# A change to a kernel

A Trainium2 kernel in Tile. Each change is traced through the code before it is run; then its result is given, and at the end why.

## The reference

~~~python
import numpy as np
def setup_inputs():
    m, k, n = 4096, 4096, 4096
    return {
        "a": np.random.randn(m, k).astype(np.float32),
        "b": np.random.randn(k, n).astype(np.float32),
        "alpha": np.float32(0.01),
    }
def reference(a: np.ndarray, b: np.ndarray, alpha: np.float32) -> np.ndarray:
    x = np.matmul(a, b)
    return np.where(x > 0, x, alpha * x)
import numpy as _np_drawn
_drawn = setup_inputs
def setup_inputs():
    _np_drawn.random.seed(242238721)
    return _drawn()
~~~

## The kernel

This version passes the check below. Parts that the changes do not touch are left out, as marked.

~~~python
from contextlib import ExitStack
import concourse.bass as bass
import concourse.tile as tile
from concourse import mybir
from concourse._compat import with_exitstack
from concourse.masks import make_identity
P = 128
DT = mybir.dt.float16
BF16 = mybir.dt.bfloat16
FP32 = mybir.dt.float32
U32 = mybir.dt.uint32
SQUARE = mybir.ActivationFunctionType.Square
I32 = mybir.dt.int32
ADD = mybir.AluOpType.add
SUB = mybir.AluOpType.subtract
MULT = mybir.AluOpType.mult
MAX = mybir.AluOpType.max
MIN = mybir.AluOpType.min
LE = mybir.AluOpType.is_le
GE = mybir.AluOpType.is_ge
X = mybir.AxisListType.X
XY = mybir.AxisListType.XY
KC = 8
KW = KC * P
KU = 4
RUNS = [2, 1]
NT = 512
MT = 4
RM = MT * P
TURNS = [[0], [0, 1], [1, 2, 3], [2, 3]]
CACHED = 2
LAST = 1
OTHERS = (0, 3)
KEPT_T = {CACHED: 1, 0: 2, 3: 2}
EVEN = 4.0
GREATEST = 1e7
LEAST = 1.0
@with_exitstack
def kernel_body(
    ctx: ExitStack,
    tc: tile.TileContext,
    a: bass.AP,
    b: bass.AP,
    alpha,
    out: bass.AP,
):
    nc = tc.nc
    M, K = a.shape
    K2, N = b.shape
    assert K == K2 == KU * KW
    alpha = float(alpha)
    G = M // (2 * RM)
    J = N // (2 * NT)
    small_pool = ctx.enter_context(tc.tile_pool(name="small", bufs=1))
    a_pool = ctx.enter_context(tc.tile_pool(name="ablk", bufs=2))
    x_pool = ctx.enter_context(tc.tile_pool(name="x", bufs=3))
    b_pool = ctx.enter_context(tc.tile_pool(name="bblk", bufs=2))
    a16_pool = ctx.enter_context(tc.tile_pool(name="a16", bufs=3))
    c_pool = ctx.enter_context(tc.tile_pool(name="c", bufs=2))
    dram_pool = ctx.enter_context(tc.tile_pool(name="kept", bufs=1, space=bass.MemoryType.DRAM))
    psum_pool = ctx.enter_context(tc.tile_pool(name="psum", bufs=1, space=bass.MemoryType.PSUM))
    ident = small_pool.tile([P, P], DT, name="ident")
    make_identity(nc, ident)
    ctx.enter_context(tc.manual_schedule())
    w = small_pool.tile([P, NT], DT, name="w")
    nc.vector.memset(w, 0.0)
    x = small_pool.tile([P, 8], FP32, name="x")
    nc.vector.memset(x, 0.0)
    b_two = [x_pool.tile([P, KC // 2, 2 * NT], FP32, name="b_in", tag="x") for _ in range(2)]
    b_in = [b_two[c // 4][:, c % 4, :] for c in range(KC)]
    a_in = x_pool.tile([P, MT, KW], FP32, name="a_in", tag="x")
    per = KC // RUNS[0]
    src = b[:per * P, :2 * NT].rearrange("(p c) n -> p c n", p=P)
    half = per * P // 2
    nc.sync.dma_start(a_in[:, 0, :half], a[:P, :half])
    nc.scalar.dma_start(a_in[:, 0, half:2 * half], a[:P, half:2 * half])
    nc.scalar.dma_start(b_in[0][:, :NT], src[:, 0, :NT])
    nc.sync.dma_start(b_in[0][:, NT:], src[:, 0, NT:])
    nc.scalar.activation(x, x, SQUARE)
    wp = psum_pool.tile([P, NT], FP32, name="wp", tag="ps3")
    for _ in range(11):
        nc.tensor.matmul(wp, w[:, :P], w, start=True, stop=True)
    at = {}
    bt = {}
    def new_a(g, h, u):
        if (g, h, u) not in at:
            tag = f"a{h + 1}{u // 2 + 1}"
            at[g, h, u] = a_pool.tile([P, KC // 2, RM, 2], DT, name=tag, tag=tag)
        return at[g, h, u]
    def new_b(j, u, nt):
        if (j, u, nt) not in bt:
            tag = f"b{u // 2 + 1}{nt + 1}"
            bt[j, u, nt] = b_pool.tile([P, KC, NT], DT, name=tag, tag=tag)
        return bt[j, u, nt]
    def load_a(row, k0, kw, tiles, to, dt=DT):
        kc = kw // P
        held = []
        def fetch():
            a16 = a16_pool.tile([P, 4 * tiles, kw // 4], dt, name="a16")
            for q in range(4):
                src = a[row:row + tiles * P, k0 + q * kw // 4:k0 + (q + 1) * kw // 4]
                nc.gpsimd.dma_start(a16[32 * q:32 * q + 32], src.rearrange("(g i) w -> i g w", i=32))
            held.append(a16)
        def turn(t0=0, t1=tiles):
            parts = to(t0, t1)
            n = kc // 2 // len(parts)
            src = (held[0][:, 4 * t0:4 * t1, :].rearrange("p g w -> p (g w)").bitcast(U32)
                   .rearrange("p (g j c) -> p g c j", j=32, c=kc // 2))
            for i, part in enumerate(parts):
                nc.vector.transpose(
                    part.rearrange("p c m e -> p c (m e)").bitcast(U32)
                    .rearrange("p c (g i) -> p g c i", i=32),
                    src[:, :, i * n:(i + 1) * n, :],
                )
        turn.held = held
        return fetch, turn
    def pieces_a(g, h, u, urgent=False):
        if u >= 2 or g:
            return [whole_half(g, h, mt, u // 2) for mt in range(MT) if u % 2 == 0]
        tiles = 2 * RUNS[u]
        kw = KW // RUNS[u]
        def piece(mt, tiles, r):
            def to(t0, t1):
                rows = slice((mt + t0) * P, (mt + t1) * P)
                return [new_a(g, h, u)[:, r * kw // P // 2:(r + 1) * kw // P // 2, rows, :]]
            row = ((g * 2 + h) * MT + mt) * P
            return load_a(row, u * KW + r * kw, kw, tiles, to)
# ... lines 128 to 131 left out
    def whole_half(g, h, mt, half):
        def to(t0, t1):
            rows = slice((mt + t0) * P, (mt + t1) * P)
            return [new_a(g, h, 2 * half + k)[:, :, rows, :] for k in range(2)]
        return load_a(((g * 2 + h) * MT + mt) * P, half * 2 * KW, 2 * KW, 1, to)
    def rows_of(mat, u, c, wide, whole):
        if u >= 2 or whole:
            per = 2 * KC
            k0 = u // 2 * 2 * KW
            c += u % 2 * KC
        else:
            per = KC // RUNS[u]
            k0 = u * KW + c // per * per * P
        return mat[k0:k0 + per * P, :].rearrange("(p c) n -> p c n", p=P)[:, c % per:c % per + wide, :]
    def b_rows(j, u, c, wide, nt=None, whole=False):
        n0 = j * 2 * NT + (nt or 0) * NT
        return rows_of(b[:, n0:n0 + (2 * NT if nt is None else NT)], u, c, wide, whole)
    def load_b(j, u, c, wide, nt):
        nc.gpsimd.dma_start(new_b(j, u, nt)[:, c:c + wide, :], b_rows(j, u, c, wide, nt))
    def place(g, h, mt, j, nt):
        row = ((g * 2 + h) * MT + mt) * P
        col = (j * 2 + nt) * NT
        return out[row:row + P, col:col + NT]
    def places(g, h, mt, j, nt):
        row = ((g * 2 + h) * MT + mt) * P
        col = (j * 2 + nt) * NT
        return out[row:row + 2 * P, col:col + NT].rearrange("(m p) n -> p m n", p=P)
    def plain(t):
        return t.rearrange("p c m e -> p (c m e)").rearrange("p (c m) -> p c m", c=KC)
    def a_cols(t, c, mt, is_plain=False):
        rows = slice(mt * P, (mt + 1) * P)
        return plain(t)[:, c, rows] if is_plain else t[:, c // 2, rows, c % 2]
    def new_bank(i):
        return psum_pool.tile([P, NT], FP32, name="ps", tag=f"ps{i}")
    stats = small_pool.tile([P, 3, 2, 16], FP32, name="stats")
# ... lines 167 to 169 left out
    class Measure:
        def __init__(self, which, parts, pairs, room=None):
            self.which, self.parts, self.pairs, self.room = which, parts, pairs, room
            self.held = []
        def place(self, n):
            if self.room is not None:
                return self.room[n] if isinstance(self.room, list) else self.room[:, n]
            return a16_pool.tile([P, 2048], BF16, name="sq", tag="a16")
        def square(self, n):
            to = self.place(n)
            nc.scalar.activation(to, self.parts[n], SQUARE)
            self.held.append(to)
        def begin(self):
            for n in range(3):
                self.square(n)
        def end(self):
            total, *more = self.held[:3]
            nc.vector.tensor_add(total, total, more[0])
            if len(self.held) == 3:
                self.square(3)
            nc.vector.tensor_add(total, total, more[1])
            nc.vector.tensor_add(total, total, self.held[3])
            fold(self.which, total, self.place(2), self.pairs)
    def fold(which, total, turned, pairs, weight=1.0):
        n = 1024
        nc.vector.tensor_add(total[:, :n], total[:, :n], total[:, n:2 * n])
        if not pairs:
            n = 512
            nc.vector.tensor_add(total[:, :n], total[:, :n], total[:, n:2 * n])
        nc.vector.transpose(turned[:, :n].bitcast(U32), total[:, :n].bitcast(U32))
        r = small_pool.tile([P, 16], FP32, name="r")
# ... lines 201 to 210 left out
    class MeasureFirst(Measure):
        def end(self):
            for pairs, n in ((False, 0), (True, 2)):
                if n:
                    self.square(3)
                total = self.held[n]
                nc.vector.tensor_add(total, total, self.held[n + 1])
                fold(self.which, total, self.held[n + 1], pairs, 2.0)
    def halves(t):
        t = t.rearrange("p x y -> p (x y)") if len(t.shape) == 3 else t.rearrange("p c m e -> p (c m e)")
        return [t[:, :2048], t[:, 2048:]]
    def mm(ps, h, u, mt, nt, c, first, last):
        nc.tensor.matmul(
            ps, a_cols(at[0, h, u], c, mt, (h, u) == (0, 0)), bt[0, u, nt][:, c, :],
            start=first, stop=last,
        )
# ... lines 227 to 235 left out
    for i, (_, h, u, _, _) in enumerate(steps):
        made = pieces_a(0, h, u, i == 1) if i else []
        more = []
        if u not in seen:
            more = [lambda u=u, c=c, nt=nt: load_b(0, u, c, 2, nt)
                    for c in range(0, KC, 2) for nt in range(2)]
# ... lines 242 to 249 left out
    def leaky(t):
        nc.vector.scalar_tensor_tensor(t, t, alpha, t, op0=MULT, op1=MAX if alpha <= 1 else MIN)
    def spill(t, h, mt, banks):
        for nt in range(2):
            kept = part[h][:, mt, nt * NT:(nt + 1) * NT]
            if t == 0:
                if nt:
                    nc.vector.tensor_copy(kept, banks[mt, nt])
                else:
                    nc.scalar.copy(kept, banks[mt, nt])
            else:
                nc.vector.tensor_add(kept, banks[mt, nt], kept)
    def leave_first(h, mt):
        kept = part[h][:, mt, :]
        leaky(kept)
        row = (h * MT + mt) * P
        if h == 0:
            nc.sync.dma_start(out[row:row + P, :2 * NT], kept)
        else:
            stores.append((out[row:row + P, :2 * NT], kept))
    runs = RUNS[0]
    rw = per * P
    a_rounded = a_pool.tile([P, MT, KW], DT, name="a_rounded", tag="a22")
# ... lines 273 to 275 left out
    for what, i, *more in order:
        if what == "a":
# ... lines 278 to 280 left out
            if (i, r) != (0, 0):
                nc.sync.dma_start(a_in[:, i:i + tiles, k], src)
        elif i:
            nc.sync.dma_start(b_in[i], b_rows(0, 0, i, 1)[:, 0, :])
    a0 = new_a(0, 0, 0)
    both = []
    def round_a(i, r, tiles):
        k = slice(r * rw, (r + 1) * rw)
        nc.vector.tensor_copy(a_rounded[:, i:i + tiles, k], a_in[:, i:i + tiles, k])
    def turn_a(i, r, tiles):
# ... lines 291 to 294 left out
        else:
            tag = "ps7" if r else f"ps{4 + i}"
            turned = psum_pool.tile([P, per, 2 if r else 1, P], DT, name="turned", tag=tag)
# ... lines 298 to 311 left out
    def round_b(i):
        for nt, copy in ((0, nc.scalar.copy), (1, nc.vector.tensor_copy)):
            copy(new_b(0, 0, nt)[:, i, :], b_in[i][:, nt * NT:(nt + 1) * NT])
    there = {"a": [], "b": []}
    waiting = []
    late = []
    banks = {}
    open_bank = {"late": False}
    def mm0(mt, c, nt, stop=False):
        if (mt, nt) == (MT - 1, 1) and not open_bank["late"]:
            late.append(c)
            return
        started = (mt, nt) in banks
        if not started:
            banks[mt, nt] = new_bank(2 * mt + nt)
        mm(banks[mt, nt], 0, 0, mt, nt, c, not started, stop)
    def work(keep=0):
        now = waiting[:len(waiting) - keep]
        del waiting[:len(now)]
        for nt in range(2):
            for mt, c in now:
                mm0(mt, c, nt)
    def ahead(n):
        return next(m for m in range(len(order) - n) if order[n + 1 + m][0] == "b")
# ... lines 336 to 358 left out
    room = x_pool.tile([P, 4, KC // 2 * RM], BF16, name="room", tag="x")
    part[0] = x_pool.tile([P, MT, 2 * NT], FP32, name="part", tag="x")
    for fetch in fetches[1]:
        fetch()
    for nt in range(2):
# ... lines 364 to 374 left out
    c_rooms = [c_pool.tile([P, 2048], BF16, name="sq", tag=f"c{n % 2}") for n in range(4)]
    first_columns = [
        Measure(1, halves(bt[0, 0, nt]) + halves(bt[0, 1, nt]), False, places)
        for nt, places in enumerate((room, c_rooms))]
    for i in range(1, len(steps)):
        t, h, u, first, last = steps[i]
        head = 0 if not new[i] else KC // 2 if last else KC
        groups = [([(mt, c) for c in range(head) for mt in range(MT)], None)]
        if i == 4:
# ... lines 384 to 398 left out
        if first:
            banks = {(mt, nt): new_bank(2 * mt + nt) for mt in range(MT) for nt in range(2)}
            if h not in part:
                part[h] = x_pool.tile([P, MT, 2 * NT], FP32, name="part", tag="x")
        for g, (todo, leaves) in enumerate(groups):
            for mt, c in todo:
                for nt in range(2):
                    mm(banks[mt, nt], h, u, mt, nt, c, first and c == 0, last and c == KC - 1)
            if i == 5 and g > 1:
                spill(t, h, leaves, banks)
            for piece, turn in enumerate(following):
                if where[piece] == g:
                    turn()
            if leaves is not None and (i != 5 or g == 1):
                spill(t, h, leaves, banks)
            if leaves is not None and t and i != 5:
                leave_first(h, leaves)
        if i == 3:
            for m in first_columns:
                m.begin()
        if i == 4:
            for m in first_columns:
                m.end()
        if i == 5:
            for mt in range(MT):
                leave_first(h, mt)
        if i == 5:
            first_measure = Measure(0, halves(at[0, 1, 0]) + halves(at[0, 1, 1]), True, room)
            first_measure.begin()
            last_columns = [
                Measure(1, halves(bt[0, 2, nt]) + halves(bt[0, 3, nt]), False, places)
                for nt, places in enumerate((room, c_rooms))]
            for n in range(4):
                last_columns[1].square(n)
        if i == 6:
            first_measure.end()
            for n in range(4):
                last_columns[0].square(n)
    last_columns[0].end()
    kept = dram_pool.tile([2, KU * KW, NT], DT, name="kept")
    kept_t = {(name, j): dram_pool.tile([2, P, KC * NT], DT, name=f"kept_{name}_{j}")
              for name in ("t3", "t2") for j in KEPT_T}
    kept_half = {j: dram_pool.tile([2, 2, P, KC * NT], DT, name=f"kept_half{j}") for j in (LAST, *OTHERS)}
    regions = [(0, j) for j in range(1, J)]
    regions += [(g, j) for g in range(1, G) for j in ([2, 0, 3, 1] if g < G - 1 else [2, 0, 1, 3])]
    def fetch_b(i, quads, ks):
        if i >= len(regions):
            return
        for half, nt in quads:
            for k in ks:
                fetch_unit(i, 2 * half + k, nt)
    def move_t(name, j, t, k, out, queue=nc.sync):
        ends = kept_t[name, j][k], t.rearrange("p c n -> p (c n)")
        queue.dma_start(*(ends if out else ends[::-1]))
    def fetch_unit(i, u, nt, later=False):
        g, j = regions[i]
        half = u // 2
        t = b_pool.tile([P, KC, NT], DT, name="b", tag=f"b{half + 1}{nt + 1}")
        have_b[i, u, nt] = t
        if later:
            nc.vector.memset(t[:, :1, :1], 0.0)
        if g > KEPT_T.get(j, G) and (half, nt) == (0, 1):
            move_t("t3", j, t, u, False)
        elif g and j == CACHED:
            nc.sync.dma_start(t, rows_of(kept[nt], u, 0, KC, True))
        elif half and (g and j == LAST or g > 1 and j in OTHERS):
            nc.sync.dma_start(t.rearrange("p c n -> p (c n)"), kept_half[j][u - 2, nt])
        else:
            for c in range(0, KC, 4):
                nc.gpsimd.dma_start(t[:, c:c + 4, :], b_rows(j, u, c, 4, nt, g > 0))
            if j == CACHED:
                wide = KC // (RUNS + [1, 1])[u]
                for c in range(0, KC, wide):
                    nc.sync.dma_start(rows_of(kept[nt], u, c, wide, False), t[:, c:c + wide, :])
    have_b = {(0, u, nt): bt[1, u, nt] for u in range(2) for nt in range(2)}
    s = {}
    whole_s = {}
    first_a = at[0, 0, 0]
    def flat(t):
        if t is first_a:
            return plain(t).rearrange("p (c e) m -> p c m e", e=2)
        return t.rearrange("p c m e -> p (c m e)")
    def like(t, other):
        return t if other is first_a else t.rearrange("p c m e -> p (c m e)")
    def a_sum(to, x0, x1, op):
        if x0 is first_a or x1 is first_a:
            f = lambda t: flat(t) if t is first_a else t
        else:
            f = flat
        nc.vector.tensor_tensor(f(to), f(x0), f(x1), op)
    def new_s(g, name):
        t = whole_s[g, name] = x_pool.tile([P, 2, KC // 2, RM, 2], DT, name=name, tag="x")
        for k in range(2):
            s[g, name, k] = t[:, k]
        return t
    def sum_a(g, name):
        blk = lambda h, half, k: at[g, h, 2 * half + k]
        if name != "s3" and (g, name, 0) not in s:
            new_s(g, name)
        for k in range(2):
            if name == "s1":
                a_sum(s[g, "s1", k], blk(1, 0, k), blk(1, 1, k), ADD)
            elif name == "s2":
                a_sum(s[g, "s2", k], s[g, "s1", k], blk(0, 0, k), SUB)
            elif name == "s3":
                s[g, "s3", k] = blk(1, 0, k)
                a_sum(s[g, "s3", k], blk(0, 0, k), blk(1, 0, k), SUB)
            else:
                a_sum(s[g, "s4", k], blk(0, 1, k), s[g, "s2", k], SUB)
    def operand(g, name, k):
        if name[0] == "s":
            return s[g, name, k]
        return at[g, int(name[1]) - 1, 2 * (int(name[2]) - 1) + k]
    def b_sum(to, x0, x1, op):
        f = lambda t: t.rearrange("p c n -> p (c n)")
        nc.vector.tensor_tensor(f(to), f(x0), f(x1), op)
    def measure(i, which, x, y):
        if which:
            tiles = [have_b[i, 2 * x + k, y] for k in ((1, 0) if regions[i][0] else (0, 1))]
        else:
            tiles = [at[regions[i][0], x, 2 * y + k] for k in range(2)]
        parts = halves(tiles[0]) + halves(tiles[1])
        if tiles[0] is first_a:
            return MeasureFirst(which, parts, None)
        return Measure(which, parts, not which)
    junk = small_pool.tile([P, NT], BF16, name="junk")
    rows_made = []
    def square_rows(piece, n, to):
        for q in range(4):
            nc.scalar.activation(junk, piece[:, q, :], SQUARE, accum_out=to[:, 4 * n + q:4 * n + q + 1])
    def note_rows(but=0):
        while len(rows_made) > but:
            r = rows_made.pop(0)
            for n, op in enumerate((MAX, MIN, ADD)):
                nc.vector.tensor_tensor(stats[:, n, 0], stats[:, n, 0], r, op)
    def judge(line):
        ends = small_pool.tile([P, 3, 2], FP32, name="ends")
        for n, op in enumerate((MAX, MIN, ADD)):
            nc.vector.tensor_reduce(ends[:, n], stats[:, n], axis=X, op=op)
        lines = dram_pool.tile([P, 6], FP32, name="lines")
        nc.sync.dma_start(lines, ends.rearrange("p n w -> p (n w)"))
        nc.sync.dma_start(line, lines.rearrange("p k -> (p k)").rearrange("(o k) -> o k", o=1))
        yield
        by = line.rearrange("o (p n w) -> o n w p", n=3, w=2)
        most, least, total, ok, more = (
            small_pool.tile([1, 2], FP32, name=name) for name in ("most", "least", "total", "ok", "more"))
        for t, n, op in ((most, 0, MAX), (least, 1, MIN), (total, 2, ADD)):
            nc.vector.tensor_reduce(t, by[:, n], axis=X, op=op)
        nc.vector.tensor_scalar(more, least, EVEN, None, op0=MULT)
        nc.vector.tensor_tensor(ok, most, more, LE)
        for t, limit, op in ((most, GREATEST, LE), (least, LEAST, GE), (total, 1e30, LE)):
            nc.vector.tensor_scalar(more, t, limit, None, op0=op)
            nc.vector.tensor_tensor(ok, ok, more, MULT)
        good = small_pool.tile([1, 1], I32, name="good")
        nc.vector.tensor_tensor(good, ok[:, :1], ok[:, 1:], MULT)
        yield good
    A11, A12, A22 = (0, 0, 0), (0, 0, 1), (0, 1, 1)
    B11, B12, B21, B22 = ((1, half, nt) for half in range(2) for nt in range(2))
    EARLY = {
        (1, 3): [B11], (1, 1): [B11], (2, 3): [B21], (2, 1): [B12], (3, 1): [B21],
    }
    MEASURED = {
# ... lines 561 to 563 left out
    PRODUCTS = [("a11", 0, 0), ("a12", 1, 0), ("s2", 0, 0), ("s3", 0, 1), ("s1", 0, 0), ("a22", 1, 0), ("s4", 1, 1)]
    HALF = NT // 2
    QUARTER = KC * HALF
    kept_s2 = dram_pool.tile([2, P, KC * RM], DT, name="kept_s2")
    kept_q = {name: dram_pool.tile([4, P, QUARTER], DT, name=f"kept_q{name}") for name in ("a22", "s4", "s1")}
    FIRST = {(2, 0), (2, 3), (3, 0), (3, 1), (3, 3)}
    kept_s3 = dram_pool.tile([P, QUARTER], DT, name="kept_s3")
    kept_x21 = {name: dram_pool.tile([P, QUARTER], DT, name=f"kept_x{name}") for name in ("a22", "s4")}
    side = 0
    def a_quarter(t):
        return t.rearrange("p (c m e) -> p c m e", m=HALF, e=2)
    def b_quarter(t):
        return t.rearrange("p (c n) -> p c n", n=HALF)
    def quarters_of_b(i, half, nt):
        return {(k, n): have_b[i, 2 * half + k, nt][:, :, n * HALF:(n + 1) * HALF]
                for k in range(2) for n in range(2)}
    def quarters_of_a(g, name):
        return {(h, k): operand(g, name, k)[:, :, h * HALF:(h + 1) * HALF, :] for h in range(2) for k in range(2)}
    def t3_of_b(y):
        nc.vector.tensor_tensor(y[0, 1], y[1, 1], y[0, 1], SUB)
    def sums_of_b(y, to, some=(2, 4, 1)):
        tt = nc.vector.tensor_tensor
        f = lambda n: b_quarter(to[n])
        if 2 in some:
            tt(f(2), y[0, 1], y[0, 0], ADD)
        if 4 in some:
            tt(f(4), y[1, 0], f(2), SUB)
        if 1 in some:
            tt(f(1), y[1, 1], f(2), SUB)
    def sums_of_a(g, name, room, some=(1, 2, 3, 4), made=None):
        x = {key: q.rearrange("p c m e -> p c (m e)") for key, q in quarters_of_a(g, name).items()}
        made = {} if made is None else made
        def make(n, x0, x1, op):
            if n not in some:
                return
            made[n] = room(n)
            f = lambda t: made[t].rearrange("p (c m) -> p c m", m=2 * HALF) if isinstance(t, int) else x[t]
            nc.vector.tensor_tensor(f(n), f(x0), f(x1), op)
            nc.sync.dma_start(kept_q[name][n - 1], made[n])
        make(1, (1, 0), (1, 1), ADD)
        make(2, 1, (0, 0), SUB)
        make(3, (0, 0), (1, 0), SUB)
        make(4, (0, 1), 2, SUB)
    def x21(g, name):
        return operand(g, name, 0)[:, :, HALF:, :]
    def by_chunk(t):
        return t.rearrange("p c m e -> p c (m e)") if len(t.shape) == 4 else t.rearrange("p (c m) -> p c m", m=2 * HALF)
    def keep_x21(g, name):
        if g < G - 1:
            nc.sync.dma_start(by_chunk(kept_x21[name]), by_chunk(x21(g, name)))
    def load_x21(g, name):
        if g:
            for c in range(KC // 2):
                nc.sync.dma_start(by_chunk(x21(g, name))[:, c], by_chunk(kept_x21[name])[:, c])
    def sums_of_s3(g, some, room=None):
        x = {key: by_chunk(q) for key, q in quarters_of_a(g, "s3").items()}
        rooms = s3_rooms(g)
        sx = {n: by_chunk(room) for n, room in rooms.items()}
        for n in some:
            if n == 4:
                sx[4] = by_chunk(room)
            x0, x1, op = {1: (x[1, 0], x[1, 1], ADD), 2: (sx[1], x[0, 0], SUB),
                          3: (x[0, 0], x[1, 0], SUB), 4: (x[0, 1], sx[2], SUB)}[n]
            nc.vector.tensor_tensor(sx[n], x0, x1, op)
            if n == 4:
                nc.sync.dma_start(kept_s3, room)
    def s3_rooms(g):
        return {1: x21(g, "a22"), 2: x21(g, "s4"), 3: x21(g, "s3")}
    def load_sums(name, to, which, queue=nc.sync):
        for n in which:
            queue.dma_start(to[n], kept_q[name][n - 1])
    def quarter_product(xq, yq, to, first=False, by_row=False, banks=1):
        order = [(c, m) for c in range(KC) for m in range(2)]
        if by_row:
            order = [(c, m) for m in range(2) for c in range(KC)]
        for c, m in order:
            rows = slice(m * P, (m + 1) * P)
            nc.tensor.matmul(
                to[m], xq[:, c // 2, rows, c % 2], yq[:, c, :],
                start=first and c == 0 and m < banks, stop=c == KC - 1, skip_group_check=True,
            )
    def into(bank):
        return [bank[:, m * HALF:(m + 1) * HALF] for m in range(2)]
    def pair(bank):
        return bank.rearrange("p (m n) -> p m n", m=2)
    def new_a16(_=None):
        return a16_pool.tile([P, QUARTER], DT, name="q16", tag="a16")
    def load_s2(g, k, later=False):
        t = s[g, "s2", k]
        if later:
            nc.vector.memset(t[:, 0, :1, :1], 0.0)
        nc.sync.dma_start(t.rearrange("p c m e -> p (c m e)"), kept_s2[k])
    def keep_s2(g):
        for k in range(2):
            nc.sync.dma_start(kept_s2[k], s[g, "s2", k].rearrange("p c m e -> p (c m e)"))
    def next_a(g, h, half):
        made = [p for k in range(2) for p in pieces_a(g, h, 2 * half + k)]
        return made
    in_quarters = False
    Y, Z = [4, 5, 6, 7], [0, 1, 2, 3]
    for i, (g, j) in enumerate(regions):
        ks = (1, 0) if in_quarters else (0, 1)
        late_s2 = in_quarters
        final = i == len(regions) - 1
        turning = i + 1 < len(regions) and regions[i + 1][0] != g
        B = lambda half, nt, k: have_b[i, 2 * half + k, nt]
        in_first = (g, j) in FIRST
        if in_first:
            shared_bank = Z[1]
            Y, Z = [Z[2], Z[3], Y[0], Z[0]], [Y[1], Y[2], Z[1], Y[3]]
        else:
            Y, Z = Z, Y
        def keep_half(some=(0, 1)):
            for nt in some:
                for k in ks:
                    nc.sync.dma_start(kept_half[j][k, nt], B(1, nt, k).rearrange("p c n -> p (c n)"))
        def product(n, banks, first):
            name, half, nt = PRODUCTS[n]
            if in_first:
                for k in ks:
                    for q in (0, 1, 3, 2):
                        for c in range(KC):
                            for m, to in enumerate(into(banks[q])):
                                nc.tensor.matmul(
                                    to, a_cols(operand(g, name, k), c, q // 2 * 2 + m),
                                    B(half, nt, k)[:, c, q % 2 * HALF:(q % 2 + 1) * HALF],
                                    start=False, stop=(k, c) == (ks[-1], KC - 1), skip_group_check=True,
                                )
                return
            ks_here = (0, 1) if n == 0 and second_of_group else ks
            todo = [(k, c) for k in ks_here for c in range(KC)]
            order = [(mt, k, c) for k, c in todo for mt in range(MT)]
            if n == 0 or n == 2 and in_fourth:
                order[-16:] = [(mt, k, c) for mt in range(MT) for k, c in todo[-4:]]
            elif n == 1:
                order[:16] = [(mt, k, c) for mt in range(MT) for k, c in todo[:4]]
            if n == 0 and late_s2:
                order = [(mt, k, c) for k in ks_here for mts in ((0, 1), (2, 3)) for c in range(KC) for mt in mts]
            for mt, k, c in order:
                t = operand(g, name, k)
                nc.tensor.matmul(
                    banks[mt], a_cols(t, c, mt, t is first_a), B(half, nt, k)[:, c, :],
                    start=first and (k, c) == todo[0], stop=(k, c) == todo[-1], skip_group_check=not first,
                )
        def new_c(side):
            pairs = [c_pool.tile([P, 2, NT], FP32, name="c", tag=f"c{side}") for _ in range(2)]
            return pairs, [pairs[mt // 2][:, mt % 2, :] for mt in range(MT)]
        def onto(y, r, n):
            if in_first:
                return into(y[2 * r + n])
            return [y[2 * r + m][:, n * HALF:(n + 1) * HALF] for m in range(2)]
        def pieces(pairs, banks):
            if in_first:
                return [(pairs[q // 2][:, :, q % 2 * HALF:(q % 2 + 1) * HALF], pair(banks[q])) for q in range(4)]
            return [(pairs[mt // 2][:, mt % 2, :], banks[mt]) for mt in range(MT)]
        def keep(banks, side):
            pairs, kept = new_c(side)
            for to, bank in pieces(pairs, banks):
                nc.scalar.copy(to, bank)
            return pairs, kept
        def add_pieces(pairs, banks):
            for to, bank in pieces(pairs, banks):
                nc.vector.tensor_add(to, bank, to)
        def fourth_in_quarters(banks, tq, sx):
            pairs, kept = new_c(side)
            b = quarters_of_b(i, 0, 1)
            x = quarters_of_a(g, "s3")
            one, other, third, fourth = banks
            t = lambda n: b_quarter(tq[n])
            block = lambda r, n: pairs[r][:, :, n * HALF:(n + 1) * HALF]
            quarter_product(x[0, 1], b[1, 0], into(fourth), True)
            quarter_product(x[0, 0], b[0, 0], into(one), True)
            nc.scalar.copy(block(0, 0), pair(one))
            quarter_product(x[1, 1], t(4), into(third), True)
            nc.scalar.copy(block(1, 0), pair(third))
            quarter_product(sx[2], t(2), into(one))
            nc.scalar.copy(block(0, 1), pair(one))
# ... lines 741 to 778 left out
            def copied(r, n, bank):
                room = pairs[r][:, :, n * HALF:(n + 1) * HALF]
                nc.scalar.copy(room, pair(bank))
                return room
            def more(r, n, room):
                if in_first:
                    nc.vector.tensor_add(pair(y[2 * r + n]), pair(y[2 * r + n]), room)
                    return
                for m, to in enumerate(onto_y(r, n)):
                    nc.vector.tensor_add(to, to, room[:, m])
# ... lines 789 to 813 left out
        def sixth_in_quarters(pairs, banks, v_pairs, v, y, tq, sq):
# ... lines 815 to 821 left out
            def more(r, n, t):
                block = pairs[r][:, :, n * HALF:(n + 1) * HALF]
                nc.vector.tensor_add(block, pair(t), block)
            def following(n, room=None):
                next_s[n] = new_a16() if room is None else room
                load_sums("s4", next_s, (n,), nc.scalar)
# ... lines 828 to 842 left out
            next_t[4] = tq[2]
            if not final:
                sums_of_b(y7, next_t, (4,))
            quarter_product(sx(3), b[0, 1], into(chain))
            nc.scalar.copy(one, chain)
            more(1, 1, chain)
            following(1, sq.get("last"))
            quarter_product(sx(4), b[1, 1], into(other))
            more(0, 1, other)
            following(3, sq.get("room"))
            quarter_product(x[1, 1], t(4), into(one))
            more(1, 0, one)
# ... lines 855 to 884 left out
        def nothing():
            while True:
                yield
# ... lines 888 to 948 left out
            def more(mt, n, bank):
                nc.vector.tensor_add(part(kept[mt], n), bank, part(kept[mt], n))
# ... lines 951 to 980 left out
        def add(acc, banks):
            for to, bank in zip(acc, banks):
                nc.vector.tensor_add(to, bank, to)
        def add_v():
            for to, more in zip(u2_pairs, v_pairs):
                f = lambda t: t.rearrange("p m n -> p (m n)")
                nc.vector.tensor_add(f(to), f(to), f(more))
        def leave(pairs, h, nt, some=(0, 1)):
            for r, t in enumerate(pairs):
                if r not in some:
                    continue
                leaky(t.rearrange("p m n -> p (m n)"))
                nc.sync.dma_start(places(g, h, 2 * r, j, nt), t)
        if i == 0:
            for u, nt in ((2, 0), (2, 1), (3, 0), (3, 1)):
# ... lines 996 to 1005 left out
        def fetch_a(h, half, n):
            if n == 0:
                coming["rows", h, half] = small_pool.tile([P, 16], FP32, name="rows", tag=f"rows{half}")
            coming[h, half][n][0]()
        def square_a(h, half, n):
            square_rows(coming[h, half][n][1].held[0], n, coming["rows", h, half])
            if n == MT - 1:
                rows_made.append(coming["rows", h, half])
        def turn_a_in(h, half, n):
            coming[h, half][n][1]()
            square_a(h, half, n)
        def bring_a(h, half, some=range(MT)):
            if turning:
                for n in some:
                    fetch_a(h, half, n)
                    turn_a_in(h, half, n)
        y = [new_bank(Y[mt]) for mt in range(MT)]
        z = [None if in_first and mt == 2 else new_bank(Z[mt]) for mt in range(MT)]
        middle, late_ones, fifth, sixth = MEASURED.get((g, j), (None, [], None, None))
        middle = middle and measure(i, *middle)
        late_ones = [measure(i, *x) for x in late_ones]
        first_of_group = i == 0 or regions[i - 1][0] != g
        in_quarters = g > 0 and not turning
        in_fourth = in_quarters and not first_of_group
        next_first = not final and regions[i + 1] in FIRST
        second_of_group = in_fourth and regions[i - 2][0] != g
        early = [measure(i, *block) for block in EARLY.get((g, j), [])]
        have_t2 = g > KEPT_T.get(j, G)
        at_once, afterwards = ([], early) if in_first or have_t2 else (early[:1], early[1:])
        for m in at_once:
            m.begin()
        if first_of_group and g:
            keep_s2(g)
        if in_first:
            shared = new_bank(shared_bank)
            first_in_quarters(y, shared, z, first_t, first_s)
            new_s(g, "s2")
            load_s2(g, ks[0])
        else:
            product(0, y, True)
        if second_of_group:
            sums_of_s3(g, (2,))
        for m in at_once:
            m.end()
        if not in_first:
            for mt in range(MT):
                nc.scalar.copy(z[mt], y[mt])
        if second_of_group:
            sums_of_a(g, "s1", new_a16)
        if have_t2:
            for k in ks:
                t = have_b[i, k, 0] = b_pool.tile([P, KC, NT], DT, name="b", tag="b11")
                move_t("t2", j, t, k, False, nc.scalar)
        for m in afterwards:
            m.begin()
            if have_t2:
                m.end()
        if middle:
            middle.begin()
        for k in ks:
            if have_t2:
                if late_s2:
                    load_s2(g, ks[1], True)
                break
            b_sum(B(0, 1, k), B(1, 1, k), B(0, 1, k), SUB)
            if late_s2 and k == ks[0]:
                load_s2(g, ks[1], True)
            b_sum(B(0, 0, k), B(0, 1, k), B(0, 0, k), ADD)
            if g == KEPT_T.get(j):
                move_t("t3", j, B(0, 1, k), k, True)
                move_t("t2", j, B(0, 0, k), k, True)
        if middle:
            middle.end()
        if i == 0:
            last_columns[1].end()
        for m in [] if have_t2 else afterwards:
            m.end()
        if final:
            judged = judge(a16_pool.tile([1, P * 6], FP32, name="line", tag="a16"))
            next(judged)
        if g == 1 and j in OTHERS or (g, j) == (0, LAST):
            keep_half((0,))
        note_rows()
        if first_of_group:
            sum_a(g, "s3")
            if g:
                sum_a(g, "s4")
        bring_a(0, 0, range(1 if g else 4))
        product(1, z, False)
        if turning and g:
            b_sum(B(1, 0, ks[0]), B(1, 0, ks[0]), B(0, 0, ks[0]), SUB)
            t3_of_b(quarters_of_b(i, 0, 1))
            bring_a(0, 0, [1, 2])
        u1_pairs, _ = keep(z, side)
        if in_fourth:
            s5 = {n: new_a16() for n in (4, 2, 1)}
            load_sums("s1", s5, (4, 2, 1))
        leave(u1_pairs, 0, 0)
        if g:
            bring_a(0, 0, [3])
        if in_fourth:
            b_sum(B(1, 0, ks[0]), B(1, 0, ks[0]), B(0, 0, ks[0]), SUB)
        if final:
            good = next(judged)
        if (g, j) == (0, LAST):
            keep_half((1,))
        for k in [] if in_fourth else ks[1:] if turning and g else ks:
            b_sum(B(1, 0, k), B(1, 0, k), B(0, 0, k), SUB)
        if turning and g:
            for n in range(3):
                fetch_a(0, 1, n)
        if first_of_group and g:
            keep_x21(g, "s4")
            sums_of_a(g, "s4", new_a16)
        if not g:
            bring_a(0, 1)
        product(2, y, False)
        if late_ones:
            late_ones[0].begin()
        u2_pairs, u2 = keep(y, 1 - side)
        if g:
            t = x_pool.tile([P, 4, QUARTER], DT, name="q", tag="x")
        if in_fourth:
            s5[3] = t[:, 3]
            load_sums("s1", s5, (3,))
            if g == 1 and j in OTHERS:
                keep_half((1,))
        if turning and g:
            tq, sx4 = {2: t[:, 0], 4: t[:, 1], 1: t[:, 2]}, t[:, 3]
            sums_of_b(quarters_of_b(i, 0, 1), tq, (2, 4, 1))
            nc.sync.dma_start(sx4, kept_s3)
        if in_fourth:
            b_sum(B(0, 0, ks[0]), B(1, 1, ks[0]), B(0, 0, ks[0]), SUB)
            y7 = quarters_of_b(i, 0, 1)
            column_halves = [slice(n * HALF, (n + 1) * HALF) for n in range(2)]
            less_t2 = [(B(1, 0, ks[1])[:, :, n], B(1, 0, ks[1])[:, :, n], B(0, 0, ks[1])[:, :, n]) for n in column_halves]
            into_t1 = [(B(0, 0, ks[1])[:, :, n], B(1, 1, ks[1])[:, :, n], B(0, 0, ks[1])[:, :, n]) for n in column_halves]
            for some in less_t2, into_t1:
                for x in some:
                    nc.vector.tensor_tensor(*x, SUB)
                if g > 1 and some is less_t2:
                    t3_of_b(y7)
        else:
            for k in ks:
                b_sum(B(0, 0, k), B(1, 1, k), B(0, 0, k), SUB)
        if i == 0:
            sum_a(g, "s4")
        if late_ones:
            late_ones[0].end()
        if in_quarters and first_of_group:
            sq = {4: t[:, 3]}
            sums_of_a(g, "a22", lambda n: sq.setdefault(n, sq[4] if n == 4 else new_a16()))
            sq["room"] = t[:, 3]
            keep_x21(g, "a22")
        z = [new_bank(Z[mt]) for mt in range(MT)]
        def s3_fourth(room):
            if second_of_group:
                sums_of_s3(g, (4,), room)
            else:
                nc.sync.dma_start(room, kept_s3)
        if in_fourth:
            y6 = quarters_of_b(i, 1, 0)
            t5 = {2: t[:, 0], 1: t[:, 1], 4: t[:, 2]}
            y5 = quarters_of_b(i, 0, 0)
            t3_of_b(y5)
            sums_of_b(y5, t5)
            if g == 1:
                t3_of_b(y7)
            tq, sq = {}, {}
            def for_the_fourth():
                tq[2] = new_a16()
                sums_of_b(y7, tq, (2,))
                yield
                tq[1] = new_a16()
                sums_of_b(y7, tq, (1,))
                s3_fourth(t[:, 0])
                yield
                sq[1] = new_a16()
                load_sums("a22", sq, (1,))
                tq[4] = t[:, 2]
                sums_of_b(y7, tq, (4,))
                yield
            v_pairs, v = new_c(side)
            fifth_in_quarters(y, z, t5, s5, v_pairs, for_the_fourth())
            z = [new_bank(Z[n]) for n in (2, 3, 1, 0)]
            t6 = {2: t[:, 1], 1: t[:, 3], 4: t[:, 2]}
            late = t[:, 0]
            fetch_b(i + 1, [(0, 0)], (1, 0))
# ... lines 1194 to 1201 left out
            sums_of_b(y6, tq, (4,))
        elif turning and g:
            v_pairs, v, parts = fourth_in_quarters(z, tq, {**s3_rooms(g), 4: a_quarter(sx4)})
            if turning:
                for n in range(3):
                    turn_a_in(0, 1, n)
            for n, (to, bank) in enumerate(parts):
                nc.vector.tensor_add(to, bank, to)
            if turning:
                add_v()
            if turning:
                z = [new_bank(Z[mt]) for mt in range(MT)]
                for mt in range(MT):
                    nc.scalar.copy(z[mt], u2[mt])
        else:
            product(3, z, True)
            v_pairs, v = keep(z, side)
        if in_quarters and first_of_group:
            tq = {2: t[:, 0], 1: t[:, 1], 4: t[:, 2]}
        fetch_b(i + 1, [(0, 1)], (1, 0) if in_fourth else (0, 1) if turning and g else ks)
        if turning:
            new_s(g + 1, "s2")
            if g:
                bring_a(0, 1, [3])
            note_rows(1)
            for n in range(3):
                fetch_a(1, 0, n)
            turn_a_in(1, 0, 0)
            fetch_a(1, 0, 3)
            load_x21(g, "a22")
            load_x21(g, "s4")
        for m in late_ones[1:]:
            m.begin()
            m.end()
        if in_quarters and first_of_group:
            t3_of_b(quarters_of_b(i, 1, 0))
            sums_of_b(quarters_of_b(i, 1, 0), tq)
            t3_of_b(quarters_of_b(i, 1, 1))
            add_v()
        if not in_fourth:
            product(4, y, False)
        if turning:
            new_s(g + 1, "s1")
        if in_quarters:
            banks = [new_bank(Z[n]) for n in range(MT)]
            tq, sq = sixth_in_quarters(u2_pairs, banks, v_pairs, v, y, tq, sq)
        else:
            add(v, y)
            leave(v_pairs, 1, 1)
        if turning:
            for n in range(1, MT):
                turn_a_in(1, 0, n)
            note_rows(1)
        if fifth:
            fifth = measure(i + 1, *fifth)
            fifth.begin()
            fifth.end()
        if not in_fourth:
            fetch_b(i + 1, [(0, 0)], ks)
        if not in_quarters:
            product(5, z, False)
            if g:
                for mt in range(MT):
                    nc.scalar.copy(u2[mt], z[mt])
            else:
                add(u2[::-1], z[::-1])
        if turning:
            bring_a(1, 1, range(3))
            for k in range(2):
                fetch_unit(i + 1, 2 + k, 0, True)
        else:
            fetch_b(i + 1, [(1, 0)], (1, 0) if in_quarters else ks)
        leave(u2_pairs, 1, 0)
        if sixth:
            sixth = measure(i + sixth[0], *sixth)
            sixth.begin()
            sixth.end()
        if turning:
            note_rows()
            fetch_a(1, 1, 3)
            coming[1, 1][3][1]()
            for name in ("s1", "s2"):
                sum_a(g + 1, name)
        if in_quarters:
            if first_of_group:
                sums_of_s3(g, (1, 3))
            rest = y, new_bank(Z[3]), new_bank(Z[2]), tq, sq
            if final:
                even, last = seventh_at_the_end(*rest, new_bank(Z[1]), new_bank(Z[0]))
            else:
                first_t, first_s = {}, {}
                between = for_the_first(tq, sq, first_t, first_s) if next_first else nothing()
                kept_c = seventh_in_quarters(*rest, between)
                fetch_b(i + 1, [(1, 1)], (1, 0))
                if not next_first:
                    new_s(g, "s2")
                    load_s2(g, 1)
                leave(kept_c, 0, 1)
        else:
            product(6, y, False)
            fetch_b(i + 1, [(1, 1)], ks)
            kept_c, _ = keep(y, side)
            if turning:
                square_a(1, 1, 3)
            leave(kept_c, 0, 1)
        side = 1 - side
    back = dram_pool.tile([MT, P, NT], FP32, name="back")
    about_to_leave = 2 * regions[-1][0], 2 * regions[-1][1] + 1
    with tc.If(even == 0):
        for m in range(M // RM):
            a_blocks = []
            for u in range(KU):
                t = a_pool.tile([P, KC // 2, RM, 2], BF16, name="a", tag=f"a{u // 2 + 1}{m % 2 + 1}")
                for mt in range(0, MT, 2):
                    to = lambda t0, t1: [t[:, :, (mt + t0) * P:(mt + t1) * P, :]]
                    fetch, turn = load_a((m * MT + mt) * P, u * KW, KW, 2, to, BF16)
                    fetch()
                    turn()
                a_blocks.append(t)
            for n in range(N // NT):
                banks = [new_bank(n % 2 * 4 + mt) for mt in range(MT)]
                cols = slice(n * NT, (n + 1) * NT)
                for u in range(KU):
                    t = b_pool.tile([P, KC, NT], BF16, name="b", tag=f"b{u // 2 + 1}{n % 2 + 1}")
                    src = b[u * KW:(u + 1) * KW, cols].rearrange("(p c) n -> p c n", p=P)
                    nc.gpsimd.dma_start(t, src)
                    for c in range(KC):
                        for mt in range(MT):
# ... lines 1330 to 1333 left out
                for mt in range(MT):
                    t = c_pool.tile([P, 2, NT], FP32, name="c", tag=f"c{side}")[:, 0]
                    nc.scalar.copy(t, banks[mt])
                    leaky(t)
                    if (m, n) == about_to_leave:
                        nc.sync.dma_start(back[mt], t)
                        nc.gpsimd.dma_start(last[mt][1], back[mt])
                    else:
                        nc.sync.dma_start(out[(m * MT + mt) * P:(m * MT + mt + 1) * P, cols], t)
    for to, t in last:
        nc.sync.dma_start(to, t)
_INS = ['a', 'b', 'alpha']
_OUTS = [((4096, 4096), 'float32')]
_NUMBERS = {'alpha': 0.009999999776482582}
def kernel(**inputs):
# ... lines 1349 to 1352 left out
    from concourse.bass_utils import run_bass_kernel_spmd as _run
    nc = _bacc.Bacc("TRN2", target_bir_lowering=False, num_devices=1)
    arrays, args = {}, []
    for name in _INS:
# ... lines 1357 to 1363 left out
        args.append(nc.dram_tensor(f"in_{name}_dram", a.shape, _mybir.dt.from_np(a.dtype), kind="ExternalInput").ap())
    for i, (shape, dtype) in enumerate(_OUTS):
        dt = _mybir.dt.from_np(_np.dtype(dtype))
        args.append(nc.dram_tensor(f"out_{i}_dram", shape, dt, kind="ExternalOutput").ap())
# ... lines 1368 to 1373 left out
~~~

## The check

Each version is built for the chip and then run in the instruction-level simulator with its race detector on. The run must end, and the outputs must be finite and agree with the reference within bounds. A version can fail by a data race, a semaphore race, a deadlock, NaN or inf, wrong values, a read of memory that it has not written, or a refusal by the build. The simulator fills memory that was never written with NaN and refuses most reads of bytes that still belong to an earlier tile. Tile gives a tile its slot at its first write; tiles of one tag take their slots in the order in which the code first writes them, while other ready work may be reordered; a deadlock over slots is found when the kernel is built.

## Change 1, to the kernel above

~~~diff
--- before.py
+++ after.py
@@ -32,6 +32,7 @@
 LAST = 1
 OTHERS = (0, 3)
 KEPT_T = {CACHED: 1, 0: 2, 3: 2}
+KEPT_IN = {(LAST, 0): 0, (LAST, 1): 0, (0, 0): 1, (0, 1): 1, (3, 0): 1, (3, 1): 0}
 EVEN = 4.0
 GREATEST = 1e7
 LEAST = 1.0
@@ -461,7 +462,7 @@
             move_t("t3", j, t, u, False)
         elif g and j == CACHED:
             nc.sync.dma_start(t, rows_of(kept[nt], u, 0, KC, True))
-        elif half and (g and j == LAST or g > 1 and j in OTHERS):
+        elif half and g > KEPT_IN.get((j, nt), G):
             nc.sync.dma_start(t.rearrange("p c n -> p (c n)"), kept_half[j][u - 2, nt])
         else:
             for c in range(0, KC, 4):
@@ -673,10 +674,12 @@
             Y, Z = [Z[2], Z[3], Y[0], Z[0]], [Y[1], Y[2], Z[1], Y[3]]
         else:
             Y, Z = Z, Y
-        def keep_half(some=(0, 1)):
-            for nt in some:
-                for k in ks:
-                    nc.sync.dma_start(kept_half[j][k, nt], B(1, nt, k).rearrange("p c n -> p (c n)"))
+        def keep_half(nt, behind=False):
+            for k in ks if KEPT_IN.get((j, nt)) == g else ():
+                t = B(1, nt, k).rearrange("p c n -> p (c n)")
+                if behind:
+                    nc.vector.tensor_copy(t[:, :1], t[:, :1])
+                nc.sync.dma_start(kept_half[j][k, nt], t)
         def product(n, banks, first):
             name, half, nt = PRODUCTS[n]
             if in_first:
@@ -1083,8 +1086,7 @@
         if final:
             judged = judge(a16_pool.tile([1, P * 6], FP32, name="line", tag="a16"))
             next(judged)
-        if g == 1 and j in OTHERS or (g, j) == (0, LAST):
-            keep_half((0,))
+        keep_half(0, not g)
         note_rows()
         if first_of_group:
             sum_a(g, "s3")
@@ -1107,8 +1109,8 @@
             b_sum(B(1, 0, ks[0]), B(1, 0, ks[0]), B(0, 0, ks[0]), SUB)
         if final:
             good = next(judged)
-        if (g, j) == (0, LAST):
-            keep_half((1,))
+        if i == 0:
+            keep_half(1)
         for k in [] if in_fourth else ks[1:] if turning and g else ks:
             b_sum(B(1, 0, k), B(1, 0, k), B(0, 0, k), SUB)
         if turning and g:
@@ -1128,8 +1130,7 @@
         if in_fourth:
             s5[3] = t[:, 3]
             load_sums("s1", s5, (3,))
-            if g == 1 and j in OTHERS:
-                keep_half((1,))
+            keep_half(1)
         if turning and g:
             tq, sx4 = {2: t[:, 0], 4: t[:, 1], 1: t[:, 2]}, t[:, 3]
             sums_of_b(quarters_of_b(i, 0, 1), tq, (2, 4, 1))
@@ -1265,6 +1266,8 @@
                     nc.scalar.copy(u2[mt], z[mt])
             else:
                 add(u2[::-1], z[::-1])
+        if not g and i:
+            keep_half(1)
         if turning:
             bring_a(1, 1, range(3))
             for k in range(2):
~~~

### Trace

1. The diff, hunk by hunk.
   - Hunk 1 adds `KEPT_IN`, a dict from `(j, nt)` to the group whose region writes that block's lower half to DRAM.
   - Hunk 2 changes the load test in `fetch_unit` for `half` = 1. It touches tags `b21`/`b22` and `kept_half`.
   - Hunk 3 rewrites `keep_half`: one `nt` per call, a filter on `KEPT_IN`, and an optional VectorE self-copy of one column before the store.
   - Hunk 4 calls `keep_half(0, not g)` in every region.
   - Hunk 5 calls `keep_half(1)` at `i == 0`.
   - Hunk 6 calls `keep_half(1)` in every `in_fourth` region.
   - Hunk 7 calls `keep_half(1)` after the sixth product for `not g and i`.

2. Constants. G = 4096 // 1024 = 4 and J = 4. `regions` is 0:(0,1), 1:(0,2), 2:(0,3), 3:(1,2), 4:(1,0), 5:(1,3), 6:(1,1), then g=2 with j = 2,0,3,1, and g=3 with j = 2,0,1,3. `LAST` is 1 and `OTHERS` is (0, 3).

3. Load test, old against new.
   - j=1: the old test was `g`; the new one is g > 0 for both nt, so it is equal.
   - j=0: g > 1 for both, equal.
   - j=3, nt=0: g > 1, equal.
   - j=3, nt=1: g > 0, where it was g > 1.
   - j=2, g=0: `.get` gives 4 and 0 > 4 is false. For g > 0 the CACHED branch comes first.
   
   The only loads that change source are therefore the two for region 5, (1,3), units u=2 and 3, nt=1. They now read `kept_half[3][0, 1]` and `kept_half[3][1, 1]`.

4. Who writes those bytes? The filter is `KEPT_IN.get((j, nt)) == g`. The call after product 5 runs for regions 1 and 2.
   - Region 1: j=2 gives None, and None == 0 is false, so nothing is stored.
   - Region 2: (3,1) gives 0 == 0, so both k are stored to `kept_half[3][k, 1]`.
   
   `kept_half` has keys 1, 0 and 3, so the index exists. The region 5 load is issued at the end of region 4, two regions after the store. It reads a DRAM tile whose accesses Tile tracks, so the load waits for the store's completion. The write exists and precedes the read.

5. Does every other load still have a writer?
   - (0,1) at i=0: `keep_half(0, True)` and, under `if i == 0`, `keep_half(1)` write `kept_half[1]` for both nt.
   - (1,0) at i=4: `keep_half(0)` matches 1 == 1. It is `in_fourth`, because g > 0, the next region has the same g, and the previous region is (1,2). So `keep_half(1)` matches (0,1):1 as well.
   - (1,3) at i=5: nt=0 matches. At nt=1, 0 == 1 is false, so nothing overwrites the copy from region 2.
   - (1,1) and all g >= 2: nothing matches.
   
   Region 8, (2,0), region 9, (2,3), and the g=3 regions then find all four parts written. Closed by the filter values.

6. Is the K permutation of the block saved in group 0 the one that group 1 needs? The group 0 load calls `b_rows(j, u, c, 4, nt, g > 0)` with whole=False. In `rows_of`, `if u >= 2 or whole` selects `per = 2 * KC` and `k0 = u // 2 * 2 * KW`. For u = 2 and 3 the flag is irrelevant: k0 = 2048, and `c += u % 2 * KC` picks chunks 0..7 or 8..15 of 16. The layouts are identical. The save is limited to half 1, where this holds. The k index of the store equals `u - 2` of the load.

7. Does B(1, 1, k) still hold raw B22 after product 5 in region 2? The writes into region 2's B tiles after their loads (`in_quarters` false, g=0) are:
   - `b_sum(B(0, 1, k), ...)`;
   - `b_sum(B(0, 0, k), ...)`;
   - `b_sum(B(1, 0, k), ...)`;
   - `b_sum(B(0, 0, k), B(1, 1, k), B(0, 0, k), SUB)`.
   
   B(1,1) appears only as a source. `t3_of_b(quarters_of_b(i, 1, 1))` stands under `in_quarters and first_of_group`, false here. The quarter bodies that are left out are not called in this region either. The bytes are raw, cast to fp16, as a fresh load would give.

8. Release of the `b22` slots after the new store. The next tiles of that tag come from `fetch_b(i + 1, [(1, 1)], ks)` after `product(6, y, False)`. That is later in the code than the store, and the two slots hold k = 0 and 1. The new write waits for the store and for the matmuls, both issued earlier. The store itself waits only for the region 2 load, which product 6 needs too. No wait points forward, so there is no cycle.

9. The queue of the changed load. Units 2 and 3 at nt=1 for region 5 move from GpSimd to sync, after `seventh_in_quarters`. In `seventh_in_quarters` the accesses to B22 are partly left out, but they all precede `fetch_b` in the code. The sync instructions behind it are `load_s2(g, 1)` and the stores of `leave(kept_c, 0, 1)`. Can something ahead of the load depend on one of those? Each of them comes later in the code, none of them touches a tile whose slot an instruction ahead needs, and the waits of a DMA are taken on its issuing sequencer. The queue may stall until the seventh product has read B22, but it then continues. The transition from (1,3) to (1,1) has the same shape.
   
   The dtypes match too: `kept_half` is fp16 and the tile is fp16. The Trainium skill's DMA page ties casts to GpSimd, and there is no cast here. The [P, 4096] shapes agree.

10. The self-copy: `nc.vector.tensor_copy(t[:, :1], t[:, :1])` runs only in region 0, nt=0, on B(1,0,0) and B(1,0,1). Both operands are SBUF, fp16, [128,1], and start at the tile base, so alignment and engine are legal. Input and output are exactly the same address, with a single element per partition. The overlap hazard that the VectorE page gives for 2x_2P concerns partial overlaps of longer runs, and one element cannot be split. The value does not change.
    
    Ordering: the gpsimd load is a tracked write before the copy. The store and `product(1, z, False)` are tracked reads after it. `b_sum(B(1, 0, k), ...)` later waits for the store.

11. Can the self-copy block VectorE for ever? It waits for region 0's unit 2 and 3 loads. Their exact lines in the `i == 0` block are partly left out, but the old code also stored these tiles at this place, so `have_b` holds them by then. Their slots come from step tiles whose accessors all precede the region loop. `sum_a(g, "s3")` and the `leaky` work behind the copy feed only later instructions. The cost is a delay at most.

12. Python details. `for k in ks if cond else ():` parses as a loop over the conditional expression. `t` is local to `keep_half`, so the outer `t` used for `s5[3] = t[:, 3]` is untouched. No call with the old tuple argument remains in the printed lines. SBUF and PSUM use does not grow, and no DRAM tile is added.

13. Weighing. No fault was found. The riskiest new access is the region 5 load of `kept_half[3][k, 1]`. It is closed by the store in region 2 under `if not g and i:`, and its layout by `if u >= 2 or whole`. What remains uncertain are the bodies left out. The forecast is that the run ends with right values.

Verdict before the run: it passes the check (chance of passing: 93 in 100).

### Result

The version passed the check.

## Why change 1 passed

A near version deadlocked:

~~~text
DeadlockException: Deadlock detected!
Tile b_1022 (needed by I-1023, InstDMACopy from kernel.py::469) is waiting for a slot of tag 'b21' of pool 'bblk' (bufs=2); all of that tag's slots are held by b21_500, b21_603.
If the tiles on a line above must be live at the same time, raise bufs= for their tag or give some of them another tag.
  line 1374, in kernel: with _tile.TileContext(nc) as tc:
~~~

From that version to this one:

~~~diff
--- before.py
+++ after.py
@@ -33,5 +33,5 @@
 OTHERS = (0, 3)
 KEPT_T = {CACHED: 1, 0: 2, 3: 2}
-KEPT_IN = {(LAST, 0): 0, (LAST, 1): 0, (0, 0): 0, (0, 1): 1, (3, 0): 1, (3, 1): 1}
+KEPT_IN = {(LAST, 0): 0, (LAST, 1): 0, (0, 0): 1, (0, 1): 1, (3, 0): 1, (3, 1): 0}
 EVEN = 4.0
 GREATEST = 1e7
@@ -1087,8 +1087,5 @@
             judged = judge(a16_pool.tile([1, P * 6], FP32, name="line", tag="a16"))
             next(judged)
-        keep_half(0)
-        if i == 0:
-            for k in ks:
-                nc.sync.dma_start(kept_half[0][k, 0], bt[0, 2 + k, 0].rearrange("p c n -> p (c n)"))
+        keep_half(0, not g)
         note_rows()
         if first_of_group:
~~~

The place where it could most easily have broken is the slot handover of tag `b21` in region 0. The step tiles of that tag, `bt[0, 2, 0]` and `bt[0, 3, 0]`, fill both of its slots (`bufs=2`). Region 0's units 2 and 3 at nt=0 can be written only once every access to them is done.

In this version the printed accesses to those two tiles end before the region loop. `keep_half(0, not g)` stores only `B(1, 0, k)`, the new tiles.

The near version first called `keep_half(0)`, which stores the new tiles. Behind it on sync came the stores of `bt[0, 2 + k, 0]` into `kept_half[0]`. The first store needs the new load, the load needs an old slot, and the old slot stays held until the store behind is done. The message fits: `b_1022` waits for tag `b21`, held by `b21_500` and `b21_603`. The names bear this out: `new_b` names a tile after its tag, so the holders are step tiles, while `fetch_unit` names its tiles `b`, and the first of those to need tag `b21` is region 0's.

With `(0, 0): 1` the old tiles need no store, because region 4, (1,0), saves the block itself. The deciding rule, that a slot is freed only after all accesses to its tile, comes from the code's tile lifetimes and the message.

On a chip. No chip run of this version is shown, and a pass in the simulator leaves that open.

The trace in hindsight. Step 11 decided it: "all precede the region loop" is the fact the near version breaks. The printed squares of `last_columns` agree, since all are issued at `i == 5` and `i == 6` of the steps, though the region 0 load lines are left out.

Step 8 is false in "waits only for the region 2 load". The store is on sync behind the stores of `leave(v_pairs, 1, 1)`, so it waits its turn after them too. Those need products 3 and 4, which come earlier, so no cycle follows.

Step 9 leaned on the left-out body of `seventh_in_quarters`. The pass settles its doubt about a stalled queue and step 11's about the self-copy, in build and simulator only.

To carry over. When a change adds a DRAM save of a tile, check whether a later tile of the same tag already needs its slot, and whether the save sits on its queue behind an instruction that needs that later tile.
